# A change to a kernel

A Trainium2 kernel in raw Bass. Each change is traced through the code before it is run; then its result is given, and at the end why.

## The inputs

From the reference program:

~~~python
D_MODEL = 1024
BATCH = 1
SEQ = 256
DEPTH = 2
DEC_BATCH = 8
DEC_SEQ = 1
PAST_LEN = 2048
PAGE_SIZE = 128
N_EVEN = (DEPTH + 1) // 2
N_ODD = DEPTH // 2
MIX_WIDTH = D_MODEL
HG_HEADS = 4
HG_DK = 128
HG_DV = MIX_WIDTH // 2 // HG_HEADS
GLA_HEADS = 4
GLA_DV = MIX_WIDTH // 2 // GLA_HEADS
GLA_DK = GLA_DV // 2
GLA_RANK = 16
GLA_GATE_NORM = 16.0
ML_HEADS = 4
ML_DV = MIX_WIDTH // ML_HEADS
ML_DK = ML_DV // 2
CONV_W = 4
ML_QK = 2 * ML_HEADS * ML_DK
D_FF_DENSE = 2816
D_FF_EXPERT = 3584
N_EXPERTS = 8
TOP_K = 2
CHUNK = 64
EPS = 1e-5
ALPHA = (2.0 * DEPTH) ** 0.25
BETA = (8.0 * DEPTH) ** -0.25
EVEN_WIDTHS = (HG_HEADS * HG_DK, HG_HEADS * HG_DK, HG_HEADS * HG_DV, HG_HEADS * HG_DV,
               GLA_HEADS * GLA_DK, GLA_HEADS * GLA_DK, GLA_HEADS * GLA_DV, GLA_HEADS * GLA_DV,
               GLA_RANK)
EVEN_IN = (2 * HG_HEADS * HG_DK + 2 * HG_HEADS * HG_DV + 2 * GLA_HEADS * GLA_DK
           + 2 * GLA_HEADS * GLA_DV + GLA_RANK)
F32 = jnp.float32
~~~

The reference program's inputs, by name, type and shape:

~~~text
x_prompt: float32 [1, 256, 1024]
x_sample: float32 [8, 1, 1024]
state_hgrn: float32 [1, 8, 4, 128, 128]
state_gla: float32 [1, 8, 4, 64, 128]
state_mlstm_C: float32 [1, 8, 4, 128, 256]
state_mlstm_n: float32 [1, 8, 4, 128]
state_mlstm_m: float32 [1, 8, 4]
state_mlstm_conv: float32 [1, 8, 3, 1024]
w_in_even: float32 [1, 1024, 3600]
hg_lower_bounds: float32 [2, 512]
w_gk: float32 [1, 16, 256]
b_gk: float32 [1, 256]
gn_hg: float32 [1, 128]
gn_gla: float32 [1, 128]
w_out_even: float32 [1, 1024, 1024]
w1_dense: float32 [1, 1024, 2816]
w3_dense: float32 [1, 1024, 2816]
w2_dense: float32 [1, 2816, 1024]
w_in_odd: float32 [1, 1024, 3080]
b_gate_odd: float32 [1, 8]
conv_w: float32 [1, 4, 1024]
conv_b: float32 [1, 1024]
hn_w: float32 [1, 1024]
w_out_odd: float32 [1, 1024, 1024]
w_router: float32 [1, 1024, 8]
w1_moe: float32 [1, 8, 1024, 3584]
w3_moe: float32 [1, 8, 1024, 3584]
w2_moe: float32 [1, 8, 3584, 1024]
ln1_g: float32 [2, 1024]
ln1_b: float32 [2, 1024]
ln2_g: float32 [2, 1024]
ln2_b: float32 [2, 1024]
~~~

## The kernel

This version passes the check below. Parts that the changes do not touch are left out, as marked.

~~~python
import concourse.bass as bass
from concourse import mybir
from contextlib import ExitStack
import numpy as np
F32 = mybir.dt.float32
F32R = mybir.dt.float32r
I32 = mybir.dt.int32
U32 = mybir.dt.uint32
ALU = mybir.AluOpType
ACT = mybir.ActivationFunctionType
AX = mybir.AxisListType
P = 128
D = 1024
KD = D // P
NP_ = 256
NS = 8
N = NP_ + NS
# ... lines 18 to 30 left out
MH = 4
MDV = 256
# ... lines 33 to 43 left out
NSPLIT = 4
# ... lines 45 to 60 left out
ARENA = 23376
# ... lines 62 to 69 left out
IN1 = [i for l in IN1_LOADS for i in l]
# ... lines 71 to 91 left out
def bc(ap, shape):
    return ap.to_broadcast(list(shape))
def decoder_step(nc, A):
    ctx = ExitStack()
    with ctx:
# ... lines 97 to 104 left out
        def sem(name):
            return ctx.enter_context(nc.semaphore(name))
# ... lines 107 to 118 left out
        bgate = sb("bgate", [MH, 2])
        m0 = sb("m0", [MH, NS])
        X = sb("X", [P, KD, N])
        R = sb("R", [P, KD, N])
        SQ = sb("SQ", [P, KD, N])
        state = in_arena("state", [P, STATE], F32, ARENA - STATE)
        arena = in_arena("arena", [P, ARENA], F32, 0)
# ... lines 126 to 135 left out
        ident, ones = con_("ident"), con_("ones")
        eps, one = con_("eps"), con_("one")
        cur = [0]
        def region(cols, rows=P):
# ... lines 140 to 171 left out
        vrows = nc.dram_tensor("vrows", (NS, D), F32).ap()
# ... lines 173 to 190 left out
        vrow1 = ucsg[0:NS, 0:D]
        qkf = region(KD * N)
        qk = qkf.rearrange("p (j n) -> p j n", j=KD)
        ogf = region(KD * N)
        og = ogf.rearrange("p (j n) -> p j n", j=KD)
        vtokf = region(2 * D)
        vtok = vtokf.rearrange("p (a n) -> p a n", a=2)
        Dkf = region(2 * 384)
        Dk = Dkf.rearrange("p (a n) -> p a n", a=2)
# ... lines 200 to 207 stand in the diff
        Cout = region(2 * 257).rearrange("p (a n) -> p a n", a=2)
        acol = region(2 * MH).rearrange("p (s h) -> p s h", s=2)
        fwb = region(MH * 3 * NS).rearrange("p (h w b) -> p h w b", h=MH, w=3)
        n0 = region(MH * NS).rearrange("p (h b) -> p h b", h=MH)
        ki = region(MH * NS).rearrange("p (h b) -> p h b", h=MH)
        qns = region(2 * MH * NS).rearrange("p (i h b) -> p i h b", i=2, h=MH)
# ... lines 214 to 216 left out
        hssq = region(KD * NS).rearrange("p (j b) -> p j b", j=KD)
        stds = region(MH * NS).rearrange("p (h b) -> p h b", h=MH)
        rows = region(5 * N, MH).rearrange("p (i n) -> p i n", i=5)
        bcrow = region(NP_ + 3 * NS, MH)
        enrow = region(NP_, MH)
        lm = region(NS, MH)
# ... lines 223 to 225 left out
        Cs = state[:, 0:8192].rearrange("p (h b n) -> p h b n", h=MH, b=NS)
        h1 = R
# ... lines 228 to 263 left out
        psum_ready = sem("psum_ready")
# ... lines 265 to 276 left out
        r_ready, centred, sq_ready, rstd_ready, scaled, x_ready = (sem("r_ready"), sem("centred"), sem("sq_ready"),
# ... lines 278 to 282 left out
        lgi_ready, lga_ready, lgl_ready, rows_ready, exprow_ready = (sem("lgi_ready"), sem("lga_ready"), sem("lgl_ready"),
                                                                     sem("rows_ready"), sem("exprow_ready"))
        arg_ready, decay_ready, p1_ready = sem("arg_ready"), sem("decay_ready"), sem("p1_ready")
        kw_ready, h1_ready, dabs_ready = sem("kw_ready"), sem("h1_ready"), sem("dabs_ready")
        vrow1_ready, vrow1_stored, vb1_loaded = sem("vrow1_ready"), sem("vrow1_stored"), [sem(f"vb1_loaded{b}") for b in range(NS)]
        fwb_ready, qn_ready, kv_ready, cnew_ready = sem("fwb_ready"), sem("qn_ready"), sem("kv_ready"), sem("cnew_ready")
        cout_ready, hs_ready, hcs_ready, hssq_ready, stds_ready = (sem("cout_ready"), sem("hs_ready"), sem("hcs_ready"),
                                                                   sem("hssq_ready"), sem("stds_ready"))
# ... lines 291 to 302 left out
        y_psum, yh_ready, yl_ready = sem("y_psum"), sem("yh_ready"), sem("yl_ready")
# ... lines 304 to 309 stand in the diff
            loads.append(("w_in0", IN0[s], 2))
# ... lines 311 to 331 left out
        jobs += [("mix", 0, j) for j in range(KD)] + [("mean", 0), ("var", 0)]
# ... lines 333 to 347 stand in the diff
        jobs += [("lg", t) for t in range(3)] + [("xt", t, a) for t in range(3) for a in range(2)] + ["rank", "count"]
        J = {n: i for i, n in enumerate(jobs)}
        NJOB = len(jobs)
        assert len(J) == NJOB
# ... lines 352 to 357 left out
        TIN1 = len(tiles)
# ... lines 359 to 365 left out
        def wait_tile_used(eng, g):
            name = tiles[g][2]
            if name[0] != "w2":
                eng.wait_ge(psum_ready, J[name] + 1)
            elif name[1] < FD - 1:
                eng.wait_ge(w2_used, name[1] + 1)
            else:
                eng.wait_ge(psum_ready, J[("mix", 1, KD - 1)] + 1)
        def wait_h_free(eng, f):
            if f < KD:
                eng.wait_ge(psum_ready, J[("h3", FD - 1)] + 1)
            else:
                eng.wait_ge(w2_used, f - KD + 1)
        def see(eng, name):
            eng.wait_ge(psum_ready, J[name] + 1)
            return bank[J[name] % 8]
        def freed(name):
# ... lines 383 to 388 stand in the diff
            def settle(self, ins):
                ins.then_inc(self.s, 1)
                self.n += 1
                self.eng.wait_ge(self.s, self.n)
            def start(self, ins):
                ins.then_inc(self.s, 1)
                self.n += 1
            def wait(self):
                self.eng.wait_ge(self.s, self.n)
        block = ctx.enter_context(nc.Block())
        @block.sync
        def _(sp):
            sp.dma_start(X[:], A["x"]).then_inc(x_loaded, 16)
            sp.dma_start(wgr[:], A["w_gr"]).then_inc(x_loaded, 16)
# ... lines 403 to 431 left out
        def _(pe):
            at = [0]
            def job(name):
                assert jobs[at[0]] == name, (jobs[at[0]], name)
                n = at[0]
                at[0] += 1
                if n >= 8:
                    pe.wait_ge(bank_free[n % 8], n // 8)
                return bank[n % 8]
            def done(ins):
                ins.then_inc(psum_ready, 1)
            def product(out, lhs, rhs, k):
                for c in range(k):
                    mm = pe.matmul(out, lhs(c), rhs(c), start=(c == 0), stop=(c == k - 1))
                return mm
# ... lines 447 to 695 left out
            def value_turns(h):
                for i in range(2):
                    wait_taken(pe, ("y", V1 + 2 * h + i))
                out = job(("vt1", h))
                for i in range(4):
                    mm = pe.transpose(out[:, i * P:(i + 1) * P], v1[:, 2 * h + i // 2, (i % 2) * P:(i % 2 + 1) * P], ident)
                done(mm)
# ... lines 703 to 714 left out
            def spread_row(part, h):
                row = bcrow[:, 0:NP_] if part == "bc" else enrow
                done(pe.matmul(job((part, h))[:, 0:NP_], picks[h], row, start=True, stop=True))
            def key_scores(h):
                pe.wait_ge(qk_ready, max(QK1.index(h), QK1.index(MH + h)) + 1)
                q, k = qk[:, h, :], qk[:, MH + h, :]
                out = job(("kt1", h))
                for s in range(2):
                    mm = pe.transpose(out[:, s * P:(s + 1) * P], k[:, s * P:(s + 1) * P], ident)
                done(mm)
                out = job(("sc1", h))
# ... lines 726 to 732 stand in the diff
                out = job(("num", h))
                for v in range(2):
                    c0 = h * MDV + v * P
                    pe.matmul(out[:, v * NP_:(v + 1) * NP_], vtok[:, 0, c0:c0 + P], pr[:, 0:NP_], start=True, stop=False)
                    mm = pe.matmul(out[:, v * NP_ + P:(v + 1) * NP_], vtok[:, 1, c0:c0 + P], pr[:, NP_:NP_ + P],
# ... lines 738 to 742 left out
            def final_state(h):
# ... lines 744 to 751 left out
            def state_products(p):
                out = job(("ns", p))
                for h in range(MH):
                    mm = pe.matmul(out[32 * h:32 * h + 32, :], qk[:, h, N - 32:N], Cs[:, h, 2 * p:2 * p + 2, :], start=True, stop=True)
                done(mm)
            def turned_state_products(p):
                wait_taken(pe, ("ns", p))
                turned_products(("tns", p), nsb[:, p % 2, :])
            def sample_value_rows(m):
                out = job(("vs1", m))
                for i in range(4):
                    mm = pe.transpose(out[0:NS, i * P:(i + 1) * P], v1[:, 4 * m + i, NP_:N], ident)
                done(mm)
            def head_mean(h):
                pe.wait_ge(h1_ready, h + 1)
                done(product(job(("hm", h))[:, 0:NP_], lambda c: ones, lambda c: h1[:, 2 * h + c, 0:NP_], 2))
            def head_square(h):
# ... lines 769 to 844 stand in the diff
            for t, (t0, n) in enumerate(TT):
                done(product(job(("lg", t))[0:n, 0:NE], lambda c: X[:, c, t0:t0 + n], lambda c: wrout[:, c, :], KD))
# ... lines 847 to 955 left out
        def _(act):
# ... lines 957 to 967 left out
            def round_tile(g):
                load, part, _ = tiles[g]
                act.wait_ge(slot_loaded[load % RING], 16 * (load // RING + 1))
                if g >= NSPLIT:
                    wait_tile_used(act, g - NSPLIT)
                A_(whi[:, g % NSPLIT, :], ring[:, load % RING, part * D:(part + 1) * D], ACT.Copy).then_inc(high_ready, 1)
# ... lines 974 to 1186 left out
            def take_values1(i):
                take(("y", V1 + i), v1[:, i, :], ACT.Copy).then_inc(freed(("y", V1 + i)), 1)
            def take_gate1(i):
                own.settle(take(("y", OG1 + i), og[:, i, :], ACT.Exp, scale=-1.0))
                act.nop().then_inc(freed(("y", OG1 + i)), 1)
                own.settle(A_(og[:, i, :], og[:, i, :], ACT.Ln, bias=one))
                A_(og[:, i, :], og[:, i, :], ACT.Exp, scale=-1.0).then_inc(og_ready, 1)
            def take_turned_values1(h):
                for s in range(2):
                    own.start(A_(vtok[:, s, 2 * h * P:(2 * h + 2) * P].rearrange("p (j n) -> p j n", j=2),
                                 see(act, ("vt1", h))[:, :].rearrange("p (j s n) -> p j s n", j=2, s=2)[:, :, s, :],
                                 ACT.Copy))
                own.wait()
                act.nop().then_inc(freed(("vt1", h)), 1)
            def decays1(h):
# ... lines 1202 to 1208 left out
                own.wait()
                act.nop().then_inc(freed(("bc", h)), 1)
                act.nop().then_inc(decay_ready, 1)
            def size_of_sum(h):
                if h >= 2:
                    act.wait_ge(h1_ready, h - 1)
# ... lines 1215 to 1221 stand in the diff
            def take_state_products(p):
                if p >= 2:
                    act.wait_ge(psum_ready, J[("tns", p - 2)] + 1)
                take(("ns", p), nsb[:, p % 2, :], ACT.Copy, n=512).then_inc(freed(("ns", p)), 1)
            def squares(h):
                act.wait_ge(hc_ready, h + 1)
                A_(hsq[:, 2 * h:2 * h + 2, 0:NP_], h1[:, 2 * h:2 * h + 2, 0:NP_], ACT.Square).then_inc(hsq_ready, 1)
            def head_scale(h):
# ... lines 1230 to 1358 stand in the diff
                    act.wait_ge(slot_loaded[s % RING], 16 * (s // RING + 1) + j * (16 * FE // RING))
                if not first:
                    act.wait_ge(granule_used, j * GPJ + (g + 1))
# ... lines 1362 to 1368 stand in the diff
                    if t == 0 and a == 1:
# ... lines 1370 to 1412 left out
        def _(dve):
# ... lines 1414 to 1598 left out
            def sample_state(i):
# ... lines 1600 to 1604 left out
                else:
                    own.wait()
                    V.tensor_tensor(s0, s0, Sp[0], ALU.add).then_inc(snew_ready, 1)
# ... lines 1608 to 1611 left out
            def residual(n):
                for k in range(KD):
                    for g in SPLIT_IN[n][k]:
                        rest_of_tiles(g, g + 1)
                    V.scalar_tensor_tensor(out=R[:, k, :], in0=X[:, k, :], scalar=ALPHA, in1=see(dve, ("mix", n, k))[:, 0:N],
# ... lines 1617 to 1626 stand in the diff
                else:
                    dve.wait_ge(psum_ready, NJOB + 1)
                    out = bank[0]
                for i in range(KD // 2):
# ... lines 1631 to 1636 stand in the diff
                    dve.nop().then_inc(freed(("mean", n)), 1)
                for k in range(KD + 1):
# ... lines 1639 to 1641 left out
                    if n < 2 and k >= 1:
                        dve.wait_ge(xh_ready, KD * (n + 2) + k)
                        V.scalar_tensor_tensor(out=Xl[:, k - 1, :], in0=R[:, k - 1, :], scalar=vec_(LN_OF[n][1], k - 1),
                                               in1=Xh[:, k - 1, :].bitcast(F32), op0=ALU.add, op1=ALU.subtract).then_inc(xl_ready, 1)
                if n >= 2:
                    dve.wait_ge(x_ready, KD * (n + 1))
            residual(0)
            layernorm(0)
            for f in range(FD):
                dve.wait_ge(silu_ready, f + 1)
                V.tensor_tensor(hT[:, f, :], sil[:, f % 2, :], see(dve, ("h3", f))[:, 0:N], ALU.mult).then_inc(h_ready, 1)
# ... lines 1653 to 1691 left out
            def gated_qk(i):
                n = QK1.index(i)
                dve.wait_ge(sg_ready, n + 1)
                V.tensor_tensor(qk[:, i, :], uc[:, n % 3, :], sg[:, n % 2, :], ALU.mult).then_inc(qk_ready, 1)
# ... lines 1696 to 1710 left out
                own.start(V.scalar_tensor_tensor(out=Pr[:, a, :], in0=see(dve, ("sc1", h))[:, 0:384], scalar=ML_SCALE,
                                                 in1=Dk[:, a, :], op0=ALU.mult, op1=ALU.mult))
# ... lines 1713 to 1720 left out
                own.settle(V.tensor_tensor(t, t, see(dve, ("en", h))[:, 0:NP_], ALU.max))
# ... lines 1722 to 1727 left out
            def centre(h):
                hh = h1[:, 2 * h:2 * h + 2, 0:NP_]
                own.settle(V.scalar_tensor_tensor(out=hh, in0=bc(see(dve, ("hm", h))[:, 0:NP_].unsqueeze(1), [P, 2, NP_]),
                                                  scalar=-1.0 / MDV, in1=hh, op0=ALU.mult, op1=ALU.add))
                dve.nop().then_inc(freed(("hm", h)), 1)
                dve.nop().then_inc(hc_ready, 1)
            def normed1(h):
                dve.wait_ge(hstd_ready, h + 1)
                for v in range(2):
                    own.start(V.scalar_tensor_tensor(out=h1[:, 2 * h + v, 0:NP_], in0=h1[:, 2 * h + v, 0:NP_],
                                                     scalar=vec_("hn", 2 * h + v), in1=hsq[:, 2 * h, 0:NP_],
                                                     op0=ALU.mult, op1=ALU.mult))
                own.wait()
            def gated1(h):
                dve.wait_ge(og_ready, 2 * h + 2)
                y = og[:, 2 * h:2 * h + 2, 0:NP_]
                own.start(V.tensor_tensor(y, y, h1[:, 2 * h:2 * h + 2, 0:NP_], ALU.mult))
# ... lines 1745 to 1752 left out
            def take_state_products(p):
                diag = bass.AP(see(dve, ("tns", p)).tensor, N % 32 + 16 + 2 * p, [[512, P], [32, MH], [P, 2], [2 * P + 1, 2]])
                own.settle(V.tensor_scalar(hs[:, :, :, 2 * p:2 * p + 2], diag, ML_SCALE, None, ALU.mult))
                dve.nop().then_inc(freed(("tns", p)), 1)
# ... lines 1757 to 1765 left out
            def sample_outputs():
                qn = see(dve, "qn")[:, 0:MH * NS].rearrange("p (h b) -> p h b", h=MH)
# ... lines 1768 to 1775 left out
                dve.nop().then_inc(freed("qn"), 1)
# ... lines 1777 to 1780 left out
            def centre_samples():
                mean = see(dve, "hms")[:, 0:MH * NS].rearrange("p (h b) -> p h b", h=MH)
                for v in range(2):
                    own.start(V.scalar_tensor_tensor(out=hs[:, :, v, :], in0=mean, scalar=-1.0 / MDV, in1=hs[:, :, v, :],
                                                     op0=ALU.mult, op1=ALU.add))
                own.wait()
                dve.nop().then_inc(freed("hms"), 1)
                dve.nop().then_inc(hcs_ready, 1)
            def normed_samples():
                dve.wait_ge(stds_ready, 1)
# ... lines 1791 to 1907 stand in the diff
                rest_of_input(og, k, 4)
            residual(2)
            layernorm(2)
            def rest_of_granule(j, g):
                s = NL + g // 3
                dve.wait_ge(whi_ready, j * GPJ + (g + 1))
                V.tensor_tensor(wlo[:, g % NSPLIT, :], ring[:, s % RING, (g % 3) * D:(g % 3 + 1) * D],
# ... lines 1915 to 1921 stand in the diff
                own.settle(V.tensor_copy(L[0:n, t, :], see(dve, ("lg", t))[0:n, 0:NE]))
# ... lines 1923 to 1925 left out
            own.start(V.tensor_tensor(w12[:, 0, :], mx[:, :, 1], mx[:, :, 0], ALU.subtract))
            own.start(V.tensor_copy(ixf, idx[:]))
            own.wait()
# ... lines 1929 to 2043 left out
        def _(pool):
# ... lines 2045 to 2057 left out
            pool.dma_start(A["o_state0p"], S).then_inc(stored0, 16)
            pool.wait_ge(vrow_stored, 16)
            pool.wait_ge(psum_ready, J[("mix", 0, KD - 1)] + 1)
# ... lines 2061 to 2063 left out
            for i in range(2):
                r = slice(GLA_DK * i, GLA_DK * (i + 1))
                for j in range(GPAIR):
                    pool.dma_start(vb[r, :, HG + j, :], bc(wide[:, j, i, :].unsqueeze(0), [GLA_DK, NS, P])).then_inc(vb_loaded, 16)
            pool.wait_ge(snew_ready, NS)
            pool.dma_start(A["o_state0s"], state[:, 0:6144]).then_inc(stored0, 16)
            pool.wait_ge(tap_ready, 3 * KD)
            with nc.allow_non_contiguous_dma(reason="three columns of each row"):
                pool.dma_start(A["o_convp"], tail).then_inc(stored1, 16)
# ... lines 2073 to 2090 stand in the diff
            pool.dma_start(A["o_Cs"], state[:, 0:8192]).then_inc(stored, 16)
            def fetch_rows():
# ... lines 2093 to 2102 left out
                pool.nop().then_inc(row_clear, 1)
                fetch_rows()
# ... lines 2105 to 2111 stand in the diff
    "o_convs": (P, KD, 3 * NS), "o_m": (MH, 1 + NS), "o_Cp": (P, MH, MDV + 1), "o_ns": (P, MH, NS),
    "o_Cs": (P, MH * NS * MDV),
# ... lines 2114 to 2132 left out
def _layout(i):
# ... lines 2134 to 2139 left out
    hq, hf, hi, hg, gq, gk, gv, gg, gr = (w[:, s:e] for s, e in zip(ends[:-1], ends[1:]))
# ... lines 2141 to 2181 left out
    A = {n: nc.dram_tensor(f"in_{n}", t.shape, mybir.dt.from_np(t.dtype), kind="ExternalInput").ap()
         for n, t in arrays.items()}
    for n, shape in _OUT.items():
        A[n] = nc.dram_tensor(n, shape, F32, kind="ExternalOutput").ap()
# ... lines 2186 to 2205 left out
~~~

## The check

Each version is built for the chip and then run in the instruction-level simulator with its race detector on. The run must end, and the outputs must be finite and agree with the reference within bounds. A version can fail by a data race, a semaphore race, a deadlock, NaN or inf, wrong values, a read of memory that it has not written, or a refusal by the build. The simulator fills memory that was never written with NaN and refuses most reads of bytes that still belong to an earlier tile.

## Change 1, to the kernel above

~~~diff
--- before.py
+++ after.py
@@ -200,8 +200,8 @@
         Pr = region(2 * 384).rearrange("p (a n) -> p a n", a=2)
         kw = region(2 * 256).rearrange("p (a s n) -> p a s n", a=2, s=2)
         DK_AT = cur[0] - 2 * (384 + 384 + 256)
-        vb1 = [vtokf[:, 0:D], vtokf[:, D:2 * D], qkf[:, 0:D], qkf[:, D:2 * D], ogf[:, 0:D], ogf[:, D:2 * D],
-               arena[:, DK_AT:DK_AT + D], arena[:, DK_AT + D:DK_AT + 2 * D]]
+        vb1 = [qkf[:, 0:D], qkf[:, D:2 * D], vtokf[:, 0:D], vtokf[:, D:2 * D], arena[:, DK_AT:DK_AT + D],
+               arena[:, DK_AT + D:DK_AT + 2 * D], ogf[:, 0:D], ogf[:, D:2 * D]]
         arg = region(2 * 256).rearrange("p (a n) -> p a n", a=2)
         t1 = region(2 * NP_).rearrange("p (a n) -> p a n", a=2)
         nsb = region(2 * 512).rearrange("p (a n) -> p a n", a=2)
@@ -304,6 +304,7 @@
         gt_ready, sc_psum, sc_added = sem("gt_ready"), sem("sc_psum"), sem("sc_added")
         out_ready = sem("out_ready")
         stored0, stored1, stored = sem("stored0"), sem("stored1"), sem("stored")
+        cp_stored = [sem(f"cp_stored{h}") for h in range(MH)]
         loads = []
         for s in range(0, 28, 2):
             assert IN0[s + 1] == IN0[s] + 1
@@ -333,15 +334,14 @@
         for f in range(FD):
             jobs += [("h1", f), ("h3", f)]
         jobs += [("mix", 1, j) for j in range(KD)] + [("mean", 1), ("var", 1)]
-        behind1 = {2: ["gg"], 3: [("vt1", 0)], 5: ["acol", "fw", ("bc", 0), ("bc", 1)], 6: [("kt1", 0), ("sc1", 0)],
-                   7: [("kt1", 1), ("sc1", 1)], 8: [("en", 0), ("num", 0), ("den", 0)], 9: [("C", 0), ("vt1", 1)],
-                   10: [("ns", 0), ("en", 1)], 11: [("num", 1), ("den", 1)], 12: [("ns", 1), ("hm", 0)],
-                   13: [("C", 1), ("tns", 0), ("bc", 2)], 14: [("kt1", 2), ("sc1", 2), ("ns", 2)],
-                   15: [("vt1", 2), ("tns", 1), ("hm", 1)], 16: [("en", 2), ("num", 2), ("den", 2)],
-                   17: [("bc", 3), ("kt1", 3), ("sc1", 3), ("ns", 3)],
-                   18: [("vt1", 3), ("tns", 2), ("tns", 3), "qn", ("vs1", 0), ("vs1", 1)],
-                   19: [("en", 3), ("num", 3), ("den", 3)], 20: [("hm", 2), ("hv", 0)], 21: ["hms", ("hm", 3), ("C", 2)],
-                   22: [("hv", 1), ("hv", 2), "hvs"], 23: [("hv", 3), ("C", 3)]}
+        behind1 = {3: ["gg"], 5: [("vt1", 0)], 7: ["acol", "fw", ("bc", 0), ("bc", 1)], 8: [("kt1", 0), ("sc1", 0), ("ns", 0)],
+                   9: [("kt1", 1), ("sc1", 1), ("vt1", 1)], 10: [("en", 0), ("num", 0), ("den", 0)], 11: [("C", 0), ("ns", 1)],
+                   12: [("en", 1), ("num", 1), ("den", 1)], 13: [("hm", 0), ("bc", 2), ("tns", 0)],
+                   14: [("kt1", 2), ("sc1", 2), ("C", 1)], 15: [("vt1", 2), ("ns", 2), ("hv", 0)],
+                   16: [("en", 2), ("num", 2), ("den", 2)], 17: [("bc", 3), ("kt1", 3), ("sc1", 3), ("hm", 1)],
+                   18: [("vt1", 3), ("tns", 1), ("ns", 3), ("C", 2)], 19: [("en", 3), ("num", 3), ("den", 3)],
+                   20: [("vs1", 0), ("vs1", 1), ("hv", 1), "qn", ("tns", 2)], 21: [("C", 3), ("hm", 2), ("tns", 3)],
+                   22: [("hm", 3), ("hv", 2), "hms"], 23: [("hv", 3), "hvs"]}
         for s in range(24):
             jobs += [("y", IN1[s])] + behind1.get(s, [])
         jobs += [("mix", 2, j) for j in range(KD)] + [("mean", 2), ("var", 2)]
@@ -383,6 +383,10 @@
             return bank_free[J[name] % 8]
         def wait_taken(eng, name):
             eng.wait_ge(bank_free[J[name] % 8], J[name] // 8 + 1)
+        def wait_layer1_stored(eng):
+            eng.wait_ge(stored1, 16 * 4)
+            for h in range(MH):
+                eng.wait_ge(cp_stored[h], 16)
         class Own:
             def __init__(self, eng, s):
                 self.eng, self.s, self.n = eng, s, 0
@@ -726,7 +730,7 @@
                 pe.matmul(out[:, 0:NP_], k[:, 0:P], q[:, 0:NP_], start=True, stop=True)
                 done(pe.matmul(out[:, NP_:NP_ + P], k[:, P:NP_], q[:, P:NP_], start=True, stop=True))
             def weighted_values(h):
-                spread_row("en", h) if h != 1 else None
+                spread_row("en", h)
                 pe.wait_ge(p1_ready, h + 1)
                 wait_taken(pe, ("vt1", h))
                 pr = Pr[:, h % 2, :]
@@ -769,76 +773,78 @@
                 pe.wait_ge(hsq_ready, h + 1)
                 done(product(job(("hv", h))[:, 0:NP_], lambda c: ones, lambda c: hsq[:, 2 * h + c, 0:NP_], 2))
             T = TIN1
+            def sample_sum():
+                pe.wait_ge(qn_ready, 1)
+                done(pe.matmul(job("qn")[:, 0:2 * MH * NS], ones, qns, start=True, stop=True))
+            def sample_mean(name, src):
+                done(product(job(name)[:, 0:MH * NS], lambda c: ones, lambda c: src[:, c:KD:2, :], 2))
             projection_by_inputs(T, T + 3, 3)
+            projection(T + 3, T + 4, 3)
             gate_logits()
-            projection(T + 3, T + 4, 3)
+            projection(T + 4, T + 6, 3)
             value_turns(0)
-            projection(T + 4, T + 6, 3)
+            projection(T + 6, T + 8, 3)
             row_columns()
             spread_row("bc", 0)
             spread_row("bc", 1)
-            projection(T + 6, T + 7, 3)
+            projection(T + 8, T + 9, 3)
             key_scores(0)
-            projection(T + 7, T + 8, 3)
-            key_scores(1)
-            projection(T + 8, T + 9, 3)
-            weighted_values(0)
-            projection(T + 9, T + 10, 3)
-            final_state(0)
-            value_turns(1)
-            projection(T + 10, T + 11, 3)
             pe.wait_ge(state1_loaded, 16)
             pe.wait_ge(qk_ready, max(QK1.index(h) for h in range(MH)) + 1)
             state_products(0)
-            spread_row("en", 1)
+            projection(T + 9, T + 10, 3)
+            key_scores(1)
+            value_turns(1)
+            projection(T + 10, T + 11, 3)
+            weighted_values(0)
             projection(T + 11, T + 12, 3)
+            final_state(0)
+            state_products(1)
+            projection(T + 12, T + 13, 3)
             weighted_values(1)
-            projection(T + 12, T + 13, 3)
-            state_products(1)
+            projection(T + 13, T + 14, 3)
             head_mean(0)
-            projection(T + 13, T + 14, 3)
-            final_state(1)
+            spread_row("bc", 2)
             turned_state_products(0)
-            spread_row("bc", 2)
             projection(T + 14, T + 15, 3)
             key_scores(2)
-            state_products(2)
+            final_state(1)
             projection(T + 15, T + 16, 3)
             value_turns(2)
-            turned_state_products(1)
-            head_mean(1)
+            state_products(2)
+            head_square(0)
             projection(T + 16, T + 17, 3)
             weighted_values(2)
             projection(T + 17, T + 18, 3)
             spread_row("bc", 3)
             key_scores(3)
-            state_products(3)
+            head_mean(1)
             projection(T + 18, T + 19, 3)
             value_turns(3)
-            turned_state_products(2)
-            turned_state_products(3)
-            pe.wait_ge(qn_ready, 1)
-            done(pe.matmul(job("qn")[:, 0:2 * MH * NS], ones, qns, start=True, stop=True))
-            sample_value_rows(0)
-            sample_value_rows(1)
+            turned_state_products(1)
+            state_products(3)
+            final_state(2)
             projection(T + 19, T + 20, 3)
             weighted_values(3)
             projection(T + 20, T + 21, 3)
+            sample_value_rows(0)
+            sample_value_rows(1)
+            head_square(1)
+            sample_sum()
+            turned_state_products(2)
+            projection(T + 21, T + 22, 3)
+            final_state(3)
             head_mean(2)
-            head_square(0)
-            projection(T + 21, T + 22, 3)
+            turned_state_products(3)
+            projection(T + 22, T + 23, 3)
+            head_mean(3)
+            head_square(2)
             pe.wait_ge(hs_ready, 1)
-            done(product(job("hms")[:, 0:MH * NS], lambda c: ones, lambda c: h1[:, c:KD:2, NP_:N], 2))
-            head_mean(3)
-            final_state(2)
-            projection(T + 22, T + 23, 3)
-            head_square(1)
-            head_square(2)
-            pe.wait_ge(hssq_ready, 1)
-            done(product(job("hvs")[:, 0:MH * NS], lambda c: ones, lambda c: hssq[:, c:KD:2, :], 2))
+            sample_mean("hms", h1[:, :, NP_:N])
             projection(T + 23, T + 24, 3)
             head_square(3)
-            final_state(3)
+            pe.wait_ge(hssq_ready, 1)
+            sample_mean("hvs", hssq)
             projection(TOUT1, NT, 4)
             layernorm(2)
             pe.wait_ge(x_ready, 3 * KD)
@@ -1215,7 +1221,7 @@
                 A_(t1[:, h % 2, :], see(act, ("den", h))[:, 0:NP_], ACT.Abs).then_inc(dabs_ready, 1)
             def take_final_state(h):
                 if h >= 2:
-                    act.wait_ge(stored1, 16 * (3 + 2))
+                    act.wait_ge(cp_stored[h - 2], 16)
                 own.settle(take(("C", h), Cout[:, h % 2, :], ACT.Copy, n=257))
                 act.nop().then_inc(freed(("C", h)), 1)
                 act.nop().then_inc(cout_ready, 1)
@@ -1230,129 +1236,131 @@
                 own.settle(take(("hv", h), hsq[:, 2 * h, 0:NP_], ACT.Ln, n=NP_, scale=1.0 / MDV, bias=eps))
                 act.nop().then_inc(freed(("hv", h)), 1)
                 A_(hsq[:, 2 * h, 0:NP_], hsq[:, 2 * h, 0:NP_], ACT.Exp, scale=-0.5).then_inc(hstd_ready, 1)
-            round_tile(TIN1 + NSPLIT)
+            def scaled_states(b):
+                for h in range(MH):
+                    own.start(A_(Cs[:, h, b, :], Cs[:, h, b, :], ACT.Copy, scale=fwb[:, h, 1, b:b + 1]))
+                own.wait()
+                act.nop().then_inc(kv_ready, 1)
+            for s in range(2):
+                round_tile(TIN1 + s + NSPLIT)
             tap(IN1[0])
-            round_tile(TIN1 + 1 + NSPLIT)
+            round_tile(TIN1 + 2 + NSPLIT)
             tap(IN1[1])
+            take_values1(0)
             sigmoid(IN1[0])
-            round_tile(TIN1 + 2 + NSPLIT)
-            take_values1(0)
+            round_tile(TIN1 + 3 + NSPLIT)
+            take_values1(1)
             act.wait_ge(lgi_ready, 1)
             own.settle(A_(rows[:, 2, :], rows[:, 1, :], ACT.Abs))
             own.settle(A_(rows[:, 2, :], rows[:, 2, :], ACT.Exp, scale=-1.0))
             A_(rows[:, 2, :], rows[:, 2, :], ACT.Ln, bias=one[0:MH]).then_inc(lga_ready, 1)
             sigmoid(IN1[1])
-            round_tile(TIN1 + 3 + NSPLIT)
-            take_values1(1)
             round_tile(TIN1 + 4 + NSPLIT)
             tap(IN1[4])
+            round_tile(TIN1 + 5 + NSPLIT)
+            tap(IN1[5])
+            take_turned_values1(0)
+            round_tile(TIN1 + 6 + NSPLIT)
+            tap(IN1[6])
+            sigmoid(IN1[4])
             act.wait_ge(lgl_ready, 1)
             own.start(A_(enrow, rows[:, 4, 0:NP_], ACT.Exp, scale=-1.0))
             own.start(A_(bcrow[:, NP_:NP_ + 2 * NS], bcrow[:, NP_:NP_ + 2 * NS], ACT.Exp))
             own.start(A_(bcrow[:, NP_ + 2 * NS:NP_ + 3 * NS], rows[:, 4, NP_:N], ACT.Exp, scale=-1.0))
             own.wait()
             act.nop().then_inc(exprow_ready, 1)
-            take_turned_values1(0)
-            round_tile(TIN1 + 5 + NSPLIT)
-            tap(IN1[5])
-            sigmoid(IN1[4])
+            round_tile(TIN1 + 7 + NSPLIT)
+            sigmoid(IN1[5])
+            tap(IN1[7])
             own.settle(take("acol", acol.rearrange("p s h -> p (s h)"), ACT.Copy, n=2 * MH))
             act.nop().then_inc(freed("acol"), 1)
             decays1(0)
-            round_tile(TIN1 + 6 + NSPLIT)
-            tap(IN1[6])
-            sigmoid(IN1[5])
-            decays1(1)
-            round_tile(TIN1 + 7 + NSPLIT)
-            tap(IN1[7])
             sigmoid(IN1[6])
             round_tile(TIN1 + 8 + NSPLIT)
             take_values1(2)
+            decays1(1)
             sigmoid(IN1[7])
-            size_of_sum(0)
+            take_state_products(0)
             round_tile(TIN1 + 9 + NSPLIT)
             take_values1(3)
-            take_final_state(0)
             take_turned_values1(1)
             round_tile(TIN1 + 10 + NSPLIT)
             tap(IN1[10])
-            take_state_products(0)
+            size_of_sum(0)
             round_tile(TIN1 + 11 + NSPLIT)
             take_values1(4)
             sigmoid(IN1[10])
-            size_of_sum(1)
+            take_final_state(0)
+            take_state_products(1)
             round_tile(TIN1 + 12 + NSPLIT)
             take_values1(5)
-            take_state_products(1)
+            size_of_sum(1)
             round_tile(TIN1 + 13 + NSPLIT)
             tap(IN1[13])
             squares(0)
-            take_final_state(1)
             round_tile(TIN1 + 14 + NSPLIT)
             take_values1(6)
+            decays1(2)
             sigmoid(IN1[13])
-            decays1(2)
-            take_state_products(2)
+            take_final_state(1)
             round_tile(TIN1 + 15 + NSPLIT)
             take_values1(7)
             take_turned_values1(2)
+            take_state_products(2)
+            head_scale(0)
             round_tile(TIN1 + 16 + NSPLIT)
             take_gate1(0)
-            squares(1)
             size_of_sum(2)
             round_tile(TIN1 + 17 + NSPLIT)
             take_gate1(1)
             decays1(3)
-            take_state_products(3)
+            squares(1)
             round_tile(TIN1 + 18 + NSPLIT)
             take_gate1(2)
             take_turned_values1(3)
+            take_state_products(3)
+            take_final_state(2)
+            round_tile(TIN1 + 19 + NSPLIT)
+            take_gate1(3)
+            size_of_sum(3)
+            round_tile(TIN1 + 20 + NSPLIT)
+            take_gate1(4)
             for m in range(2):
                 own.start(take(("vs1", m), vrow1[:, m * 512:(m + 1) * 512], ACT.Copy, n=512, rows=NS))
             own.wait()
             for m in range(2):
                 act.nop().then_inc(freed(("vs1", m)), 1)
             act.nop().then_inc(vrow1_ready, 1)
-            round_tile(TIN1 + 19 + NSPLIT)
-            take_gate1(3)
-            size_of_sum(3)
-            round_tile(TIN1 + 20 + NSPLIT)
-            take_gate1(4)
-            squares(2)
-            head_scale(0)
+            head_scale(1)
             round_tile(TIN1 + 21 + NSPLIT)
             take_gate1(5)
+            take_final_state(3)
+            squares(2)
+            round_tile(TIN1 + 22 + NSPLIT)
+            take_gate1(6)
+            squares(3)
+            head_scale(2)
             act.wait_ge(hcs_ready, 1)
             A_(hssq, h1[:, :, NP_:N], ACT.Square).then_inc(hssq_ready, 1)
-            squares(3)
-            take_final_state(2)
-            round_tile(TIN1 + 22 + NSPLIT)
-            take_gate1(6)
-            head_scale(1)
-            head_scale(2)
+            round_tile(TIN1 + 23 + NSPLIT)
+            take_gate1(7)
+            head_scale(3)
             own.settle(take("hvs", stds.rearrange("p h b -> p (h b)"), ACT.Ln, n=MH * NS, scale=1.0 / MDV, bias=eps))
             act.nop().then_inc(freed("hvs"), 1)
             A_(stds, stds, ACT.Exp, scale=-0.5).then_inc(stds_ready, 1)
-            round_tile(TIN1 + 23 + NSPLIT)
-            take_gate1(7)
-            head_scale(3)
             act.wait_ge(psum_ready, J[("y", IN1[23])] + 1)
             for h in range(MH):
                 act.wait_ge(y1_ready, h + 1)
                 round_input(og, 2 * h)
                 round_input(og, 2 * h + 1)
-            take_final_state(3)
+            scaled_states(0)
             for i in range(NSPLIT):
                 round_tile(TOUT1 + NSPLIT + i)
-                for b in (2 * i, 2 * i + 1):
-                    act.wait_ge(vb1_loaded[b], 16)
-                    for h in range(MH):
-                        own.start(A_(vb1[b][:, h * MDV:(h + 1) * MDV], vb1[b][:, h * MDV:(h + 1) * MDV], ACT.Copy,
-                                     scale=ki[:, h, b:b + 1]))
-                    own.wait()
-                    act.nop().then_inc(kv_ready, 1)
+                scaled_states(i + 1)
+            for b in range(NSPLIT + 1, NS):
+                scaled_states(b)
+            layernorm(2)
             act.wait_ge(cnew_ready, NS)
-            layernorm(2)
             def round_granule(j, g, first=False):
                 s = NL + g // 3
                 if g % 3 == 0:
@@ -1362,7 +1370,7 @@
                 A_(whi[:, g % NSPLIT, :], ring[:, s % RING, (g % 3) * D:(g % 3 + 1) * D], ACT.Copy).then_inc(whi_ready, 1)
             for g in range(NSPLIT):
                 round_granule(0, g, first=True)
-            act.wait_ge(stored1, 16 * 8)
+            wait_layer1_stored(act)
             for t, (t0, n) in enumerate(TT):
                 for a in range(2):
                     take(("xt", t, a), xtok[0:n, t, a * 512:(a + 1) * 512], ACT.Copy, n=512, rows=n).then_inc(xtok_ready, 1)
@@ -1617,10 +1625,10 @@
                                            op0=ALU.mult, op1=ALU.add).then_inc(r_ready, 1)
                     dve.wait_ge(r_ready, KD * n + k + 1)
                     dve.nop().then_inc(freed(("mix", n, k)), 1)
-                    if n == 2 and k < KD - 1:
-                        new_sample_state(k)
-                        if k == 0:
-                            new_sample_state(KD - 1)
+                    if n == 2 and k < NSPLIT:
+                        new_sample_state(k // 2, 2 * (k % 2), 2)
+                    elif n == 2 and k < KD - 1:
+                        new_sample_state(k - 2, 0, MH)
             def layernorm(n):
                 if n < 3:
                     out = see(dve, ("mean", n))
@@ -1631,6 +1639,9 @@
                     r = R[:, 2 * i:2 * i + 2, :]
                     V.scalar_tensor_tensor(out=r, in0=bc(out[:, 0:N].unsqueeze(1), [P, 2, N]), scalar=-1.0 / D, in1=r,
                                            op0=ALU.mult, op1=ALU.add).then_inc(centred, 1)
+                if n == 2:
+                    for b in range(NS - 3, NS):
+                        new_sample_state(b, 0, MH)
                 dve.wait_ge(rstd_ready, n + 1)
                 dve.wait_ge(centred, KD // 2 * (n + 1))
                 if n < 3:
@@ -1791,117 +1802,123 @@
                 own.settle(V.tensor_tensor(hs, hs, over_v(stds), ALU.mult))
                 flat = h1[:, :, NP_:N]
                 own.settle(V.tensor_tensor(flat, flat, bc(vec_("hn", 0, KD).unsqueeze(2), [P, KD, NS]), ALU.mult))
-            def new_sample_state(b):
+            def new_sample_state(b, first, n):
+                dve.wait_ge(vb1_loaded[b], 16)
                 dve.wait_ge(kv_ready, b + 1)
-                for h in range(MH):
-                    own.start(V.scalar_tensor_tensor(out=Cs[:, h, b, :], in0=Cs[:, h, b, :], scalar=fwb[:, h, 1, b:b + 1],
-                                                     in1=vb1[b][:, h * MDV:(h + 1) * MDV], op0=ALU.mult, op1=ALU.add))
-                own.wait()
-                dve.nop().then_inc(cnew_ready, 1)
+                for h in range(first, first + n):
+                    own.start(V.scalar_tensor_tensor(out=Cs[:, h, b, :], in0=vb1[b][:, h * MDV:(h + 1) * MDV],
+                                                     scalar=ki[:, h, b:b + 1], in1=Cs[:, h, b, :], op0=ALU.mult, op1=ALU.add))
+                if first + n == MH:
+                    own.wait()
+                    dve.nop().then_inc(cnew_ready, 1)
             def tile(s):
                 rest_of_tiles(TIN1 + s + NSPLIT, TIN1 + s + NSPLIT + 1)
             dve.wait_ge(conv_loaded, 32)
+            def start_rows():
+                dve.wait_ge(x_ready, 2 * KD)
+                own.start(V.tensor_scalar(rows[:, 0, :], see(dve, "gg")[0:MH, 0:N], bgate[:, 0:1], None, ALU.add))
+                own.settle(V.tensor_copy(rows[:, 1, :], see(dve, "gg")[32:32 + MH, 0:N]))
+                dve.nop().then_inc(freed("gg"), 1)
+                own.settle(V.tensor_scalar(rows[:, 1, :], rows[:, 1, :], bgate[:, 1:2], None, ALU.add))
+                dve.nop().then_inc(lgi_ready, 1)
+                own.settle(V.tensor_scalar(rows[:, 3, :], rows[:, 1, :], 0.0, None, ALU.min))
+            def finish_rows():
+                dve.wait_ge(lga_ready, 1)
+                own.settle(V.tensor_tensor(rows[:, 1, :], rows[:, 3, :], rows[:, 2, :], ALU.subtract))
+                pr = slice(0, NP_)
+                sm = slice(NP_, N)
+                own.start(V.tensor_tensor_scan(rows[:, 2, pr], bc(one[0:MH], [MH, NP_]), rows[:, 1, pr], 0.0, ALU.mult, ALU.add))
+                own.settle(V.tensor_tensor(lm, rows[:, 1, sm], m0[:], ALU.add))
+                own.settle(V.tensor_tensor(rows[:, 4, sm], lm, rows[:, 0, sm], ALU.max))
+                own.start(V.tensor_tensor(bcrow[:, NP_:NP_ + NS], rows[:, 0, sm], rows[:, 4, sm], ALU.subtract))
+                own.start(V.tensor_tensor(bcrow[:, NP_ + NS:NP_ + 2 * NS], lm, rows[:, 4, sm], ALU.subtract))
+                own.settle(V.tensor_tensor(rows[:, 0, pr], rows[:, 0, pr], rows[:, 2, pr], ALU.subtract))
+                own.settle(V.tensor_tensor_scan(rows[:, 3, pr], rows[:, 0, pr], rows[:, 0, pr], 0.0, ALU.max, ALU.max))
+                own.start(V.tensor_tensor(rows[:, 4, pr], rows[:, 2, pr], rows[:, 3, pr], ALU.add))
+                own.start(V.tensor_scalar(bcrow[:, 0:NP_], rows[:, 3, pr], -1.0, None, ALU.mult))
+                own.wait()
+                dve.nop().then_inc(rows_ready, 1)
+                dve.nop().then_inc(lgl_ready, 1)
             tile(0)
+            tile(1)
             convolution(IN1[0])
-            tile(1)
+            tile(2)
             convolution(IN1[1])
-            tile(2)
-            dve.wait_ge(x_ready, 2 * KD)
-            own.start(V.tensor_scalar(rows[:, 0, :], see(dve, "gg")[0:MH, 0:N], bgate[:, 0:1], None, ALU.add))
-            own.settle(V.tensor_copy(rows[:, 1, :], see(dve, "gg")[32:32 + MH, 0:N]))
-            dve.nop().then_inc(freed("gg"), 1)
-            own.settle(V.tensor_scalar(rows[:, 1, :], rows[:, 1, :], bgate[:, 1:2], None, ALU.add))
-            dve.nop().then_inc(lgi_ready, 1)
+            tile(3)
+            start_rows()
             gated_qk(IN1[0])
-            own.settle(V.tensor_scalar(rows[:, 3, :], rows[:, 1, :], 0.0, None, ALU.min))
-            dve.wait_ge(lga_ready, 1)
-            own.settle(V.tensor_tensor(rows[:, 1, :], rows[:, 3, :], rows[:, 2, :], ALU.subtract))
-            pr = slice(0, NP_)
-            sm = slice(NP_, N)
-            own.start(V.tensor_tensor_scan(rows[:, 2, pr], bc(one[0:MH], [MH, NP_]), rows[:, 1, pr], 0.0, ALU.mult, ALU.add))
-            own.settle(V.tensor_tensor(lm, rows[:, 1, sm], m0[:], ALU.add))
-            own.settle(V.tensor_tensor(rows[:, 4, sm], lm, rows[:, 0, sm], ALU.max))
-            own.start(V.tensor_tensor(bcrow[:, NP_:NP_ + NS], rows[:, 0, sm], rows[:, 4, sm], ALU.subtract))
-            own.start(V.tensor_tensor(bcrow[:, NP_ + NS:NP_ + 2 * NS], lm, rows[:, 4, sm], ALU.subtract))
-            own.settle(V.tensor_tensor(rows[:, 0, pr], rows[:, 0, pr], rows[:, 2, pr], ALU.subtract))
-            own.settle(V.tensor_tensor_scan(rows[:, 3, pr], rows[:, 0, pr], rows[:, 0, pr], 0.0, ALU.max, ALU.max))
-            own.start(V.tensor_tensor(rows[:, 4, pr], rows[:, 2, pr], rows[:, 3, pr], ALU.add))
-            own.start(V.tensor_scalar(bcrow[:, 0:NP_], rows[:, 3, pr], -1.0, None, ALU.mult))
-            own.wait()
-            dve.nop().then_inc(rows_ready, 1)
-            dve.nop().then_inc(lgl_ready, 1)
-            tile(3)
-            gated_qk(IN1[1])
+            finish_rows()
             tile(4)
             convolution(IN1[4])
+            gated_qk(IN1[1])
             tile(5)
             convolution(IN1[5])
+            tile(6)
             gated_qk(IN1[4])
+            convolution(IN1[6])
+            tile(7)
             own.settle(V.tensor_copy(fwb.rearrange("p h w b -> p (h w b)"), see(dve, "fw")[:, 0:MH * 3 * NS]))
             dve.nop().then_inc(freed("fw"), 1)
             arguments(0)
             arguments(1)
-            tile(6)
-            convolution(IN1[6])
             gated_qk(IN1[5])
-            weights(0)
-            tile(7)
             convolution(IN1[7])
             gated_qk(IN1[6])
+            tile(8)
+            weights(0)
+            gated_qk(IN1[7])
+            tile(9)
             weights(1)
-            tile(8)
-            gated_qk(IN1[7])
-            quotient(0)
-            tile(9)
             tile(10)
             convolution(IN1[10])
+            quotient(0)
             tile(11)
             gated_qk(IN1[10])
+            tile(12)
             quotient(1)
-            tile(12)
             centre(0)
             tile(13)
             convolution(IN1[13])
+            arguments(2)
             take_state_products(0)
-            arguments(2)
             tile(14)
+            weights(2)
             gated_qk(IN1[13])
-            weights(2)
             tile(15)
             sample_sums()
-            take_state_products(1)
-            centre(1)
             tile(16)
             quotient(2)
+            normed1(0)
             tile(17)
             arguments(3)
             weights(3)
+            centre(1)
             tile(18)
-            take_state_products(2)
-            take_state_products(3)
-            sample_outputs()
+            gated1(0)
+            take_state_products(1)
             tile(19)
             quotient(3)
             tile(20)
+            normed1(1)
+            take_state_products(2)
+            tile(21)
             centre(2)
-            normed1(0)
-            tile(21)
+            take_state_products(3)
+            sample_outputs()
+            tile(22)
+            centre(3)
+            gated1(1)
             centre_samples()
-            centre(3)
-            tile(22)
-            gated1(0)
-            normed1(1)
             normed1(2)
-            gated1(1)
+            tile(23)
             gated1(2)
-            tile(23)
+            normed1(3)
             normed_samples()
             gated_samples1(0)
             gated_samples1(1)
             gated_samples1(2)
             rest_of_input(og, 0, 4)
             rest_of_input(og, 1, 4)
-            normed1(3)
             gated1(3)
             gated_samples1(3)
             for k in range(2, KD):
@@ -1915,7 +1932,7 @@
                                 whi[:, g % NSPLIT, :].bitcast(F32), ALU.subtract).then_inc(wlo_ready, 1)
             for g in range(NSPLIT):
                 rest_of_granule(0, g)
-            dve.wait_ge(stored1, 16 * 8)
+            wait_layer1_stored(dve)
             own.start(V.memset(L, 0.0))
             own.wait()
             for t, (t0, n) in enumerate(TT):
@@ -2073,18 +2090,20 @@
                 pool.dma_start(A["o_convs"], us[:, :, 1:4, :].rearrange("p j r b -> p j (r b)")).then_inc(stored1, 16)
                 pool.wait_ge(rows_ready, 1)
                 pool.dma_start(A["o_m"], rows[:, 4, NP_ - 1:N]).then_inc(stored1, 16)
-            for h in range(MH):
-                if h == 2:
-                    pool.wait_ge(vrow1_ready, 1)
-                    pool.dma_start(vrows, vrow1).then_inc(vrow1_stored, 16)
-                    pool.wait_ge(vrow1_stored, 16)
+            for h in range(MH - 1):
                 pool.wait_ge(cout_ready, h + 1)
-                pool.dma_start(A["o_Cp"][:, h], Cout[:, h % 2, :]).then_inc(stored1, 16)
+                pool.dma_start(A["o_Cp"][:, h], Cout[:, h % 2, :]).then_inc(cp_stored[h], 16)
             pool.wait_ge(qn_ready, 1)
             pool.dma_start(A["o_ns"], n0).then_inc(stored1, 16)
-            pool.wait_ge(psum_ready, J[("C", MH - 1)] + 1)
+            pool.wait_ge(vrow1_ready, 1)
+            pool.dma_start(vrows, vrow1).then_inc(vrow1_stored, 16)
+            pool.wait_ge(vrow1_stored, 16)
             for b in range(NS):
-                if b == 4:
+                if b == 2:
+                    pool.wait_ge(psum_ready, J[("C", MH - 1)] + 1)
+                if b == 6:
+                    pool.wait_ge(cout_ready, MH)
+                    pool.dma_start(A["o_Cp"][:, MH - 1], Cout[:, (MH - 1) % 2, :]).then_inc(cp_stored[MH - 1], 16)
                     pool.wait_ge(xl_ready, 5 * KD)
                 pool.dma_start(vb1[b], bc(vrows[b:b + 1], [P, D])).then_inc(vb1_loaded[b], 16)
             pool.wait_ge(cnew_ready, NS)
@@ -2105,7 +2124,7 @@
             pool.wait_ge(out_ready, 1)
             pool.dma_start(A["o_y"], X[:]).then_inc(stored, 16)
             pool.wait_ge(stored0, 32)
-            pool.wait_ge(stored1, 16 * 8)
+            wait_layer1_stored(pool)
             pool.wait_ge(stored, 16 * 2)
 _OUT = {
     "o_y": (P, KD, N), "o_state0p": (P, KT, P), "o_state0s": (P, KT * NS * P), "o_convp": (P, KD, 3),
~~~

### Trace

1. The diff in order.
 - `vb1` permutes its eight row buffers: qkf, vtokf, Dk/Pr/kw, ogf.
 - `cp_stored[4]` is added, with `wait_layer1_stored`.
 - `behind1` and the PE sequence are reordered; `("en", 1)` joins `weighted_values(1)`.
 - `take_final_state` waits on `cp_stored[h-2]`.
 - ACT gains `scaled_states(b)` on `Cs`, drops the `vb1` scaling, and waits for `cnew_ready` only after `layernorm(2)`.
 - DVE `new_sample_state(b, first, n)` uses `ki` on `vb1` and adds `Cs`; b = 5..7 move into `layernorm`.
 - The row arithmetic becomes `start_rows`/`finish_rows`; tile work is shifted.
 - Pool stores Cp 0..2 first, then the rows, with Cp 3 at b == 6.

2. Does PE order equal the `jobs` list? Number the jobs from y0 = 0. Step 3: y3, gg 4. Step 5: y5 6, vt0 7. Step 7: y7 9, acol 10, fw 11, bc0 12, bc1 13. Step 8: y8 14, kt0 15, sc0 16, ns0 17. Step 9: y9 18, kt1, sc1 20, vt1 21. Step 13: y13 33, hm0 34, bc2 35, tns0 36. Step 18: y18 54, vt3, tns1, ns3, C2 58. Step 20: y20 63, vs0, vs1 65, hv1 66, qn 67, tns2 68. Step 23: y23 77, hv3 78, hvs 79. The PE calls follow each list, `spread_row("en", h)` for h = 1 included, so the assert in `job` holds.

3. Can the bank waits close a cycle? Job n needs the job 8 earlier freed.
 - 20 (sc1) needs 12 (bc0), freed in `decays1(0)`, ACT step 7. 21 needs 13 (bc1), ACT step 8, whose argument comes from DVE step 7.
 - 27 (C0) needs 19 (kt1), freed in `weights(1)`, DVE step 9; its decay is from ACT step 8.
 - 42 (vt2) needs 34 (hm0), `centre(0)`, DVE step 12, which waits for PE step 13. PE reaches that, since tile T+13 was split at `tile(9)`.
 - 52 (sc3) needs 44 (hv0), `head_scale(0)`, ACT step 15.
 - 66 (hv1) needs 58 (C2), ACT step 18 after `cp_stored[0]`.
 - 75 (hv2) needs 67 (qn), `sample_outputs` in DVE step 21, preceded only by hm2 71 and tns3 72.
 - 79 needs 71 (hm2), DVE step 21.
 None waits on a later job.

4. Are the q heads ready for `state_products(0)`, now after y8? It waits for `max(QK1.index(h) for h in range(MH)) + 1`. The old code waited before y11, while the old `gated_qk(IN1[10])` followed `tile(11)`, which needs y11; so a passing kernel has that maximum at index 5 or below. Now index 5 is `gated_qk(IN1[7])` after `tile(8)` and `weights(0)`. These need y8, kt0, sc0 and ACT `sigmoid(IN1[7])`, which precedes `take_state_products(0)`. No cycle. The issue point of the `state1_loaded` DMA is left out; its place among the ring loads cannot be judged.

5. Early gate work. ACT step 3 waits for `lgi_ready`, from `start_rows` after `tile(3)` and gg; the round of T+7 precedes it. `finish_rows` needs `lga_ready`, which needs only that. `exprow_ready` is in ACT step 6, before PE `row_columns` at step 7. The `uc` slots: gated 0 precedes convolution 3, gated 1 precedes 4, gated 2 precedes 5, in DVE order. The `sg` slots: sigmoid 5 follows gated 3 only through lines left out of `sigmoid`, unchanged, and gated 3 is reachable.

6. Two-slot buffers. `kw`/`Pr` slot 1 is rewritten by `weights(3)` after sc3 (52), while C1 is 40 and num1 is 31. For slot 0, sc2 is 39, C0 27 and num0 24. `nsb[0]` for p = 2 waits for tns0 (36); p = 3 waits for tns1 (56), ahead of ns3. `Cout`: slot 0 is reused after `cp_stored[0]`, slot 1 after `cp_stored[1]`, each with one DMA and value 16. That separates each store's completion, as the Trainium skill's "DMA: Bandwidth & Descriptors" asks, since an intermediate count does not say which bytes landed.

7. Can Pool overwrite live data? b = 0, 1 write qkf without the C3 wait. The PE readers of `qk` are `key_scores(3)` (51, 52) and `state_products(3)` (57). Pool has waited `cout_ready` 3, after C2 (58), and `vrow1_ready`, after vs1 (65). The DVE sums are covered by `qn_ready`. Closed by `pool.wait_ge(vrow1_ready, 1)` and `pool.wait_ge(qn_ready, 1)`. b = 2..5 write vtokf and Dk/Pr/kw, last read by C3, den3 and DVE's `weights(3)`; the wait at b == 2 covers them. DK_AT spans 768+768+512 = 2048 columns, exactly two rows of D. b = 6, 7 write ogf after `xl_ready` 5*KD, when all og has been rounded and split.

8. Is `vrow1` (in `ucsg`) written over live uc/sg? ACT writes it after vs0; PE earlier waited in the key scores for all eight `qk_ready` values. Ordered.

9. State update. Old: f*C + (ki*v). New: ACT makes f*C, DVE computes v*ki + C. Same values. `scaled_states(0)` comes after `psum_ready` for y23 (77), so ns3 has finished reading `Cs`; `fwb` was settled by DVE long before `hcs_ready`, which ACT waited for. Each ACT write is covered by `own.wait()` before `kv_ready`. `Copy` with a [P, 1] scale is a form the old code used. The DVE operands all start at partition 0.

10. DVE trips: k = 0: (0, heads 0-1); k = 1: (0, 2-3), cnew 1; k = 2, 3: b = 1; k = 4, 5, 6: b = 2, 3, 4; layernorm: 5, 6, 7; total 8. kv needs: b = 2 needs 3, reached after the `round_tile` that waits for an early out-projection job; b = 7 needs 8, issued before ACT's `layernorm(2)`. The half trips leave `own.n` pending and the second half waits for both. `vb1_loaded[6]` needs `xl_ready` 5*KD, reached before `residual(2)`. No cycle.

11. Does moving ACT's `cnew_ready` wait expose anything? In `layernorm(2)` the printed parts use R, which is a separate tensor; the first later arena-side writes still follow the wait. The rest of ACT's `layernorm` is left out. No printed line conflicts.

12. Counts: `stored1` keeps convp, convs, m and ns = 4, matching `16 * 4`. Cp 3 waits for `cout_ready` 4, issued by ACT at step 21, so `wait_layer1_stored` ends on all three engines. `vrows` is read after `vrow1_stored`. Four semaphores more; the total cannot be formed.

13. Tail of step 23: `normed1(3)` needs `head_scale(3)`, hv3 (78), and PE gets there without DVE. `normed_samples` needs hvs, which needs `hssq_ready` from ACT step 22. `round_input` waits for `y1_ready` per head, and `rest_of_input(og, 0, 4)` comes after `gated_samples1(0)`. Live.

14. Weighing: no fault was found. The riskiest new access is the early DMA into qkf, closed by the `vrow1_ready` and `qn_ready` waits; the remaining doubt is the unseen issue point of the `state1_loaded` DMA. The forecast is a pass.

Verdict before the run: it passes the check (chance of passing: 80 in 100).

### Result

The version passed the check.

## Why change 1 passed

A near version failed with a semaphore race:

~~~text
SemaphoreRace: Activation (I-8381) waits for semaphore $238 stored1 >= 64, which can be met by Pool (I-11940) (incremented it to 16), Pool (I-11941) (incremented it to 32), Pool (I-11943) (incremented it to 48), Pool (I-11945) (incremented it to 64) and also by Pool (I-11941) (incremented it to 32), Pool (I-11943) (incremented it to 48), Pool (I-11945) (incremented it to 64), Pool (I-11947) (incremented it to 80): on hardware the wait may pass after either.
~~~

From that version to this one (the hunks that bear on the fault; 4 others are left out):

~~~diff
--- before.py
+++ after.py
@@ -305,4 +305,5 @@
         out_ready = sem("out_ready")
         stored0, stored1, stored = sem("stored0"), sem("stored1"), sem("stored")
+        cp_stored = [sem(f"cp_stored{h}") for h in range(MH)]
         loads = []
         for s in range(0, 28, 2):
@@ -383,4 +384,8 @@
         def wait_taken(eng, name):
             eng.wait_ge(bank_free[J[name] % 8], J[name] // 8 + 1)
+        def wait_layer1_stored(eng):
+            eng.wait_ge(stored1, 16 * 4)
+            for h in range(MH):
+                eng.wait_ge(cp_stored[h], 16)
         class Own:
             def __init__(self, eng, s):
@@ -1217,5 +1222,5 @@
             def take_final_state(h):
                 if h >= 2:
-                    act.wait_ge(stored1, 16 * (3 + h - 1))
+                    act.wait_ge(cp_stored[h - 2], 16)
                 own.settle(take(("C", h), Cout[:, h % 2, :], ACT.Copy, n=257))
                 act.nop().then_inc(freed(("C", h)), 1)
@@ -2088,5 +2093,5 @@
             for h in range(MH - 1):
                 pool.wait_ge(cout_ready, h + 1)
-                pool.dma_start(A["o_Cp"][:, h], Cout[:, h % 2, :]).then_inc(stored1, 16)
+                pool.dma_start(A["o_Cp"][:, h], Cout[:, h % 2, :]).then_inc(cp_stored[h], 16)
             pool.wait_ge(qn_ready, 1)
             pool.dma_start(A["o_ns"], n0).then_inc(stored1, 16)
~~~

`Cout` has two slots, so `take_final_state(2)` overwrites the slot that the store of head 0 reads. The line that keeps it right is `act.wait_ge(cp_stored[h - 2], 16)`, on a semaphore that one DMA increments once.

The near version waited there for `stored1 >= 16 * (3 + h - 1)`, 64 for h = 2. Three other stores and heads 0 and 1 all increment `stored1`. Head 1 waits only for `cout_ready` 2, which ACT gives before this wait, so five increments can be in flight for a threshold of four. The message shows this: 64 is met by I-11940, I-11941, I-11943, I-11945, or without I-11940 but with I-11947, likely head 1's store. The rule is the message's; the DMA page adds that DMAs in flight on one semaphore can pass a count before the meant one has landed.

The old kernel shared `stored1` too, but waited for `16 * (3 + 2)`. Head 2's store needs `cout_ready` 3, given after that wait, so exactly five increments could meet 80. In this version the remaining `stored1` wait is `16 * 4`, the full total of four stores, so no other set can meet it.

On a chip. No chip run of this version is shown, and a pass in the simulator leaves that open.

The trace in hindsight. Step 6 decided it: it names the reuse of each `Cout` slot, the semaphore with one DMA at value 16, and the rule about intermediate counts. Step 12 adds the `stored1` total of four, which recounts. The trace did not ask why the old shared wait at 80 was safe.

One phrase of step 13 is false as written: PE does not reach hv3 (78) "without DVE". `head_square(3)` waits for `hsq_ready` 4 from ACT's `squares(3)`, which waits for `hc_ready` 4 from DVE's `centre(3)`. That call stands in DVE step 22, before `normed1(3)`, so the conclusion of no cycle there stands.

The job numbers up to hvs 79 and the `cnew_ready` trips up to 8 recount. Some closings rest on left-out lines: where kt1 is freed (step 3), `sigmoid` (step 5), the issue point of the `state1_loaded` DMA (step 4) and the rest of ACT's `layernorm` (step 11). The pass settles these doubts for the simulator only.

To carry over. When stores that share a completion semaphore are reordered or their waits retuned, count every increment that can be in flight at each wait, leaving out those ordered after the wait or after the increments that it counts. Unless the threshold equals all of them, give the store whose buffer is reused its own semaphore.
